# A change to a kernel

A Trainium2 kernel in raw Bass. Each change is traced through the code before it is run; then its result is given, and at the end why.

## The inputs

From the reference program:

~~~python
D_MODEL = 1024
BATCH = 1
SEQ = 512
DEPTH = 2
CTX_LEN = 256
GRID_W = 64
Q_BLOCK = 128
ROPE_THETA = 10000.0
EPS = 1e-6
F_GROUPS = 4
F_GROUP_DIM = 128
F_WIDTH = F_GROUPS * F_GROUP_DIM
MLA_HEADS = 8
MLA_Q_RANK = 256
MLA_KV_RANK = 256
MLA_NOPE_DIM = 64
MLA_ROPE_DIM = 32
MLA_QK_DIM = MLA_NOPE_DIM + MLA_ROPE_DIM
MLA_V_DIM = 64
MLA_WIDTH = MLA_HEADS * MLA_V_DIM
GQA_HEADS = 8
GQA_KV_HEADS = 2
GQA_GROUP = GQA_HEADS // GQA_KV_HEADS
GQA_HEAD_DIM = 64
GQA_WIDTH = GQA_HEADS * GQA_HEAD_DIM
GQA_KV_WIDTH = GQA_KV_HEADS * GQA_HEAD_DIM
N_BRANCHES = 3
D_FF = 4 * D_MODEL
N_MOD = 6
KV_COLS = MLA_KV_RANK + MLA_ROPE_DIM + 2 * GQA_KV_WIDTH
KV_SPLITS = (MLA_KV_RANK, MLA_KV_RANK + MLA_ROPE_DIM, MLA_KV_RANK + MLA_ROPE_DIM + GQA_KV_WIDTH)
REST_SPLITS = (F_WIDTH, F_WIDTH + MLA_Q_RANK, F_WIDTH + MLA_Q_RANK + GQA_WIDTH)
IN_COLS = KV_COLS + F_WIDTH + MLA_Q_RANK + GQA_WIDTH + N_BRANCHES * D_MODEL
HEAD_DIM = 64
N_A_LAYERS = DEPTH // 2
MEM_HEADS = 4
def setup_inputs(seed=0):
    out = dict(first_inputs(seed))
    for name, value in second_inputs(seed + 1).items():
        if name != "x":
            out[name + "_2"] = value
    return out
def setup_inputs(seed=0):
    import zlib
    import numpy as np
    out = dict(_drawn_inputs(seed))
    spreads = {}
    factors = {'ctx': 7.273,
     'b_ada': 4.072,
     'b_gate': 8.0,
     'mla_q_g': 8.0,
     'mla_kv_g': 8.0,
     'w_uq': 6.29,
     'w_uk': 6.879,
     'gqa_q_g': 8.0,
     'gqa_k_g': 8.0,
     'a_norm_2': 3.991,
     'a_q_norm_2': 8.0,
     'a_k_norm_2': 7.757,
     'a_lambda_q1_2': 3.689,
     'a_subln_2': 7.095,
     'kv_norm_2': 8.0,
     'b_norm_2': 8.0,
     'mem_norm_2': 8.0,
     'mem_q_norm_2': 8.0,
     'mem_k_norm_2': 8.0}
    for name, (base, spread) in spreads.items():
        noise = np.random.default_rng([zlib.crc32(name.encode()), seed]).standard_normal(out[name].shape)
        drawn = base * np.exp(spread * noise) if base else spread * noise
        out[name] = __import__('jax').numpy.asarray(drawn.astype(out[name].dtype))
    for name, factor in factors.items():
        out[name] = (out[name] * factor).astype(out[name].dtype)
    return out
~~~

## The kernel

This version passes the check below. Parts that the changes do not touch are left out, as marked.

~~~python
from collections import namedtuple
from contextlib import ExitStack, contextmanager
import itertools
from math import sqrt
import numpy as np
import concourse.bass as bass
from concourse import mybir
F32 = mybir.dt.float32
F32R = mybir.dt.float32r
I32 = mybir.dt.int32
ALU = mybir.AluOpType
ACT = mybir.ActivationFunctionType
# ... lines 13 to 17 left out
S, M = 512, 256
T = S + M
# ... lines 20 to 36 left out
SLOTS = 2
SLOT = 36 * P
# ... lines 39 to 52 left out
        self.sem, self.n = sem, 0
class Chain:
    def __init__(self, sem):
        self.sem, self.base, self.k = sem, 0, 0
# ... lines 57 to 78 left out
def build(nc, A, out):
    ctx = ExitStack()
    with ctx:
# ... lines 82 to 98 left out
        ring = [placed(f"ring{s}", SLOT) for s in range(SLOTS)]
        U = placed("U", 34128)
# ... lines 101 to 137 left out
        LO = [rounded_view(f"w_lo{s}", f"ring{s}", 0, SLOT) for s in range(SLOTS)]
        HT_LO = rounded_view("ht_lo", "HT", 0, KD, T)
        ring_full = [signal(f"ring_full{s}") for s in range(SLOTS)]
        mm_done = signal("mm_done")
        evac_done = signal("evac_done")
# ... lines 143 to 200 left out
        w_rounded = [signal(f"w_rounded{s}") for s in range(SLOTS)]
        w_split = [signal(f"w_split{s}") for s in range(SLOTS)]
# ... lines 203 to 211 left out
        def slot(s, k, n, at=0):
            return ring[s][:, at:at + k * n].rearrange("p (k n) -> p k n", n=n)
# ... lines 214 to 219 left out
        def split_operand(src, hi, lo, n):
            with block() as b:
                @b.scalar
                def _(act):
                    for k in range(KD):
                        act.activation(hi[:, k, 0:n], src[:, k, 0:n], ACT.Copy).then_inc(act_done.sem, 1)
                @b.vector
                def _(dve):
                    for k in range(KD):
                        dve.wait_ge(act_done.sem, act_done.n + k + 1)
                        last = dve.tensor_tensor(lo[:, k, 0:n], src[:, k, 0:n], hi[:, k, 0:n].bitcast(F32), ALU.subtract)
# ... lines 231 to 237 left out
        def first_loads(sp, wait):
            if at_stream[0] < len(streams):
                _, _, issue = streams[at_stream[0]]
                for s in range(SLOTS):
                    wait(s)
                    for d in issue(sp, s, s):
                        d.then_inc(ring_full[s].sem, 16)
        def gemm(G, mms, evac, depth, split=None, join=True, ready=None, loads=None, macs=None, behind=None, between=None):
            n, parts, issue = streams[at_stream[0]]
            at_stream[0] += 1
            with block(join) as b:
                @b.sync
                def _(sp):
                    for i in range(n // 2 - 1):
                        for s in range(SLOTS):
# ... lines 253 to 255 left out
                            for d in issue(sp, s, i * 2 + s + 2):
                                d.then_inc(ring_full[s].sem, 16)
# ... lines 258 to 266 left out
                def _(pe):
                    def body(i):
                        for s in range(SLOTS):
                            pe.wait_ge(ring_full[s].sem, i * (16 * parts) + ring_full[s].n + 16 * parts)
                            for g in range(G):
# ... lines 272 to 278 left out
                                for m, (bank, cols, pairs) in enumerate(mms(s, g, (s * G + g) % depth)):
                                    for k, (lhsT, rhs) in enumerate(pairs):
                                        piece = None
                                        if split and split[3] == 6 and m == 0 and k in (0, 12) and g < 3:
                                            piece = 2 * g + k // 12
                                        elif split and split[3] == 4 and g == 0 and k % 6 == 0:
                                            piece = k // 6
                                        if piece is not None:
                                            pe.wait_ge(w_split[s].sem, i * split[3] + (w_split[s].n + piece + 1))
# ... lines 288 to 292 left out
                if split:
# ... lines 294 to 296 left out
                    def splitter(eng):
                        def body(i):
                            for s in range(SLOTS):
# ... lines 300 to 302 left out
                                eng.wait_ge(ring_full[s].sem, i * (16 * parts) + ring_full[s].n + 16 * parts)
                                for q in range(pieces):
                                    piece = slice(q * cols[s] // pieces, (q + 1) * cols[s] // pieces)
                                    w, h = ring[s][:, piece], hi[s][:, piece]
# ... lines 307 to 310 left out
                                    if name[s] == "vector":
                                        eng.tensor_copy(h, w).then_inc(w_rounded[s].sem, 1)
                                    elif name[s] == "gpsimd":
                                        eng.tensor_tensor(h, w, one, ALU.mult).then_inc(w_rounded[s].sem, 1)
                                    eng.wait_ge(w_rounded[s].sem, i * pieces + (w_rounded[s].n + q + 1))
                                    eng.tensor_tensor(LO[s][:, piece], w, h.bitcast(F32),
                                                      ALU.subtract).then_inc(w_split[s].sem, 1)
# ... lines 318 to 327 left out
                    for s in range(SLOTS):
                        w_rounded[s].n += pieces * n // 2
                        w_split[s].n += pieces * n // 2
            for s in range(SLOTS):
                ring_full[s].n += 16 * parts * (n // 2)
# ... lines 333 to 374 left out
        def ada_first():
            with block(False) as b:
# ... lines 377 to 385 left out
                def _(dve):
                    dve.wait_ge(bias_turned.sem, 1)
                    turned = ps[:, 7, 0:DEPTH * 6 * KD].rearrange("p (l j) -> p l j", l=DEPTH)
                    for c in range(2):
                        for part in range(6):
                            js = slice(part * KD, (part + 1) * KD)
# ... lines 392 to 570 left out
        def gain_bias(dve, t):
            x = X[:, t, :]
            dve_chain.link(dve, dve.scalar_tensor_tensor(x, x, MV[:, t, 0:1], GB_ROWS[:, 0, :], ALU.subtract, ALU.mult))
# ... lines 574 to 581 left out
        def place_tile(act, p, l, part, t, bank):
            who = 0 if t < XT else 1
            tokens = slice(t * P, (t + 1) * P)
# ... lines 585 to 591 left out
            act.activation(HT_HI[:, :, tokens], HT[:, :, tokens], ACT.Copy).then_inc(hi_ready.sem, 1)
        def gain_tile(act, p, n, t, bank):
            tokens = slice(t * P, (t + 1) * P)
# ... lines 595 to 600 left out
            act.activation(HT_HI[:, :, tokens], HT[:, :, tokens], ACT.Copy).then_inc(hi_ready.sem, 1)
        def rest_tile(pool, p, t, n=None):
            tokens = slice(t * P, (t + 1) * P)
            pool.wait_ge(hi_ready.sem, p.hi + (t if n is None else n) + 1)
            pool.tensor_tensor(HT_LO[:, :, tokens], HT[:, :, tokens], HT_HI[:, :, tokens].bitcast(F32),
                               ALU.subtract).then_inc(ht_ready.sem, 1)
# ... lines 607 to 610 left out
        def first_ht():
            p = tile_pass(NT, NT)
            with block(False) as b:
                @b.vector
                def _(dve):
                    for t in range(NT):
# ... lines 617 to 621 left out
                        dve.tensor_scalar(XNS[:, t, :], X[:, t, :], MV[:, t, 0:1], RSTD[:, t:t + 1],
                                          ALU.subtract, ALU.mult).then_inc(xn_ready.sem, 1)
# ... lines 624 to 651 left out
        def project(nt, width, col, dst, join=True, ready=None, macs=None):
            def mms(s, g, d):
                tokens = slice(g * P, (g + 1) * P)
                return [(4 + d, width, [p for k in range(KD) for p in parts(HT_HI[:, k, tokens], HT_LO[:, k, tokens],
                                                                           *weight_parts(s, PROJECT_W, width, k, 0, width))])]
            def evac(b, n):
                @b.scalar
                def _(act):
                    def body(i):
                        for s in range(2):
                            for g in range(nt):
                                d = s * nt + g
                                act.wait_ge(mm_done.sem, i * (2 * nt) + mm_done.n + d + 1)
                                act.activation(dst[:, g, ds(i * (2 * width) + col + s * width, width)],
                                               ps[:, 4 + d % 4, 0:width], ACT.Copy).then_inc(evac_done.sem, 1)
# ... lines 667 to 681 left out
        def fourier(nt):
# ... lines 683 to 688 left out
            with block() as b:
# ... lines 690 to 721 left out
                def _(act):
                    def sums(i):
                        t0, n, toks, step, f = groups[i]
                        half = toks // 2
                        for trig in range(2):
                            src, to = ps[:, 2 * (i % 2) + trig], AB[i % 2][:, trig]
                            act.wait_ge(mm_done.sem, mm_done.n + sums_at(i, trig))
                            act.activation(to[:, 0:half + 1], src[:, 0:half + 1], ACT.Copy, scale=sqrt(step))
                            act.activation(to[:, half + 1:toks], src[:, half - 1:0:-1], ACT.Copy,
                                           scale=(1 - 2 * trig) * sqrt(step)).then_inc(evac_done.sem, 1)
                    def transform(i):
                        t0, n, toks, step, f = groups[i]
                        act.wait_ge(mm_done.sem, mm_done.n + transform_at(i))
                        act.activation(FT[:, f, t0 * P:t0 * P + toks], ps[:, 4 + i % 2, 0:toks],
                                       ACT.Copy).then_inc(evac_done.sem, 1)
# ... lines 737 to 758 left out
        def turn(dve, src, first, second, cos, sin, tmps, done=None):
# ... lines 760 to 764 left out
            dve.tensor_tensor(first, a, c, ALU.subtract)
# ... lines 766 to 804 left out
        def grouped_heads(dve, nt, nq):
# ... lines 806 to 813 left out
            for heads, src in ((KVH, kg), (H, qg)):
                for t in range(0, XT, 2):
                    two = src[:, t:t + 2]
                    turn(dve, src, two[:, :, :, 0:32], two[:, :, :, 32:64],
                         bc(rope[:, t:t + 2, 32:64], 2, heads), bc(rope[:, t:t + 2, 64:96], 2, heads),
                         tmp4(2, heads, 32, places=places))
        def transposes(jobs, stores=()):
            with block() as b:
# ... lines 822 to 831 left out
                def _(act):
                    for n, (srcs, evs) in enumerate(jobs):
# ... lines 834 to 836 left out
                        for dst, (r0, r1), (c0, c1), gain in evs:
                            src = ps[r0:r1, 2 * (n % 4):2 * (n % 4) + 2, :].rearrange("p a b -> p (a b)")[:, c0:c1]
                            last = (act.activation(dst, src, ACT.Copy) if gain is None
                                    else act.activation(dst, src, ACT.Copy, scale=gain) if isinstance(gain, float)
# ... lines 841 to 865 left out
        def up(nt, nq):
# ... lines 867 to 877 left out
            with block(False) as b:
                @b.tensor
                def _(pe):
                    for s in range(2):
                        pe.wait_ge(ring_full[s].sem, ring_full[s].n + 16 * parts)
# ... lines 883 to 888 left out
                def _(act):
                    for g, (pairs, cols, dst, gain) in enumerate(groups):
# ... lines 891 to 894 left out
                        (act.activation(dst, src, ACT.Copy) if gain is None else
                         act.activation(dst, src, ACT.Copy, scale=gain)).then_inc(evac_done.sem, 1)
                @b.sync
                def _(sp):
                    sp.wait_ge(mm_done.sem, mm_done.n + len(groups))
                    for d in streams[at_stream[0]][2](sp, 0, 0):
                        d.then_inc(ring_full[0].sem, 16)
                @b.vector
                def _(dve):
                    for i in range(HB - 1):
                        ones_row(dve, i)
                    for p in range(2):
                        ones = slice(HD, P) if p == 0 else slice(0, HD)
# ... lines 908 to 912 left out
                    for t in range(0, XT, 2):
                        dve.wait_ge(evac_done.sem, evac_done.n + 2 * t + 4)
                        two = qm[:, t:t + 2]
                        turn(dve, two, two[:, :, :, 64:80], two[:, :, :, 80:96], bc(rope[:, t:t + 2, 0:16], 2, H),
# ... lines 917 to 926 left out
            for s in range(2):
                ring_full[s].n += 16 * parts
# ... lines 929 to 939 left out
        PF = [ring[1][:, i * 512:(i + 1) * 512] for i in range(PB - 1)] + [view(at_pr + PB * 512, 512)]
# ... lines 941 to 953 left out
        def attend(l, nq):
# ... lines 955 to 989 left out
            times = sorted(
                [(at, 3, "piece", h, i) for at, h, i in piece_times] +
# ... lines 992 to 1004 left out
            prologue = early("piece", "maximum", "row")
# ... lines 1006 to 1009 left out
            with block(False) as b:
# ... lines 1011 to 1020 left out
                def _(pe):
                    def piece(h, i):
# ... lines 1023 to 1050 left out
                    def scores(g):
# ... lines 1052 to 1058 left out
                        for i in range(2 if j == 6 else 1):
                            t = XT + i if j == 6 else j
                            q = slice(S, T) if j == 6 else slice(0, S)
                            k = slice(t * P, (t + 1) * P)
# ... lines 1063 to 1070 left out
                    def values(g):
# ... lines 1072 to 1079 left out
                        for i in range(2 if j == 6 else 1):
                            t = XT + i if j == 6 else j
                            c = slice(i * M, (i + 1) * M) if j == 6 else slice(0, S)
# ... lines 1083 to 1096 left out
                    def turns(g):
                        for kind, h, i in due(g, "piece", "row"):
                            piece(h, i) if kind == "piece" else maxima_turned(h)
                    for n, (kind, h, i) in enumerate(prologue):
                        piece(h, i) if kind == "piece" else maximum(h, i) if kind == "maximum" else maxima_turned(h)
# ... lines 1102 to 1112 left out
                def _(act):
                    def piece(h, i):
# ... lines 1115 to 1117 left out
                        for what, tiles, at in piece_parts(h, i):
# ... lines 1119 to 1121 left out
                            last = act.activation(dst[0:w, c0:c1], src, ACT.Copy)
                            if not mla(h):
                                again = KL[kbuf(h)][0:HD] if what == "k" else QH[h % HB][HD:P]
                                last = act.activation(again[:, c0:c1], src, ACT.Copy)
                        last.then_inc(j_rounded.sem, 1)
                    def exponentials(g):
# ... lines 1128 to 1135 left out
                        act.activation(PH[g % PB][:, :], PF[g % PB], ACT.Copy).then_inc(p_rounded.sem, 1)
                    def inverse_sums(h, part):
                        r = h % 2 * HD
                        ones = slice(HD - r, P - r)
# ... lines 1140 to 1146 left out
                    for n, (kind, h, i) in enumerate(prologue):
                        if kind == "piece":
                            piece(h, i)
                        if (t := value_tile(n)) is not None:
                            past(act, mm_done, v_mm, t + 1)
                            act.activation(VF[:, t, :], ps[:, 5 + t % 3, :], ACT.Copy).then_inc(evac_done.sem, 1)
                    for g in range(AHEAD):
                        exponentials(g)
                    for g in range(LAST + 1):
                        exponentials(g + AHEAD)
                        for kind, h, i in due(g, "piece", "sums"):
                            piece(h, i) if kind == "piece" else inverse_sums(h, i)
                @b.vector
                def _(dve):
                    def piece_rest(h, i):
# ... lines 1162 to 1169 left out
                        for what, tiles, at in piece_parts(h, i):
# ... lines 1171 to 1175 left out
                            last = dve.tensor_tensor(lo[:, c0:c1], src[0:w], hi[0:w, c0:c1].bitcast(F32), ALU.subtract)
# ... lines 1177 to 1195 left out
                    def output(h, part):
                        r = h % 2 * HD
                        v, ones = slice(r, r + HD), slice(HD - r, P - r)
# ... lines 1199 to 1202 left out
                        dve_chain.link(dve, dve.scalar_tensor_tensor(rec[v], s, 2.0, rec[ones], ALU.subtract, ALU.mult))
# ... lines 1204 to 1227 left out
                def _(pool):
                    def rest(g):
# ... lines 1230 to 1235 left out
                        pool.tensor_tensor(PL[g % PB][:, :], PF[g % PB], PH[g % PB][:, :].bitcast(F32),
                                           ALU.subtract).then_inc(p_split.sem, 1)
                    def head_values(h, part):
# ... lines 1239 to 1242 left out
                        cols = slice(0, HD) if p == 0 else slice(HD, P)
# ... lines 1244 to 1248 left out
                        else:
                            pool.wait_ge(v_rounded.sem, vr_0 + n + 1)
                            pool.tensor_tensor(VB[p][:, :, cols], src, VA[p][:, :, cols].bitcast(F32),
                                               ALU.subtract).then_inc(v_split.sem, 1)
# ... lines 1253 to 1303 left out
        def gated(l, nq, macs):
# ... lines 1305 to 1353 left out
            def loads(sp, free):
                free(0)
                sp.dma_start(slot(0, KD, 512), rows(A["w_o"][l])[:, :, 0:512]).then_inc(ring_full[0].sem, 16)
# ... lines 1357 to 1366 left out
            for d in streams[at_stream[0]][2](nc.sync, 1, 1):
                d.then_inc(ring_full[1].sem, 16)
# ... lines 1369 to 1372 left out
            act_done.n += KD * G
            return G
        WO1 = view(at_att, KD, 512)
        SUMS = view(at_att + 4096, 2, 512)
        TIMES = ALPHA * ALPHA
        def wo_bank(l, t):
            return 4 + 2 * (t % 2 if l else 1 - t % 2)
        def mix_xn(l, t):
            return XN if t < 3 - l else view(at_att + 4096 + t % 2 * D + D, D)
        def mix_late(l):
            return {2: 2, 4: 3} if l else {3: 4, 6: 5}
        def mix_turn_bank(l, t):
            return wo_bank(l, t) if t in mix_late(l).values() else 2 * (t % 2)
        def mix_norm(l, nq, G, macs):
            order = ([(0, 0), (0, 1), (1, 0), (1, 1)] if l else [(0, 0), (1, 0), (0, 1), (1, 1)]) + [(t, h) for t in range(2, nq) for h in range(2)]
            place = {th: i for i, th in enumerate(order)}
            second = place[0, 1]
            late = mix_late(l).values()
            mixed, mixed_now = evac_done, evac_done.n
            p = tile_pass(nq, 2 * nq)
            wo_done, wo_taken = z_ready, z_taken
            with block(False) as b:
                @b.tensor
                def _(pe):
                    for i, (t, h) in enumerate(order):
                        if i == 0:
                            pe.wait_ge(ring_full[0].sem, ring_full[0].n + 16)
                            pe.wait_ge(mixed.sem, mixed_now - G + 3)
                        if i == 1:
                            pe.wait_ge(mixed.sem, mixed_now)
                        if i == second:
                            pe.wait_ge(wo_loaded.sem, wo_loaded.n + 16)
                        if i == 2:
                            macs.pe(pe, KD - 1)
                            macs.all_taken(pe)
                        if t >= 2:
                            pe.wait_ge(wo_taken.sem, wo_taken.n + place[t - 2, h] + 1)
                        w = WO1 if h else slot(0, KD, 512)
                        for k in range(KD):
                            last = pe.matmul(ps[:, wo_bank(l, t) + h, :], MIX[:, k, t * P:(t + 1) * P], w[:, k, :],
                                             start=(k == 0), stop=(k == KD - 1))
                        last.then_inc(wo_done.sem, 1)
                        if h == 0 and t >= 2:
                            turn_tile(pe, p, t - 2, mix_xn(l, t - 2), mix_turn_bank(l, t - 2))
                @b.vector
                def _(dve):
                    def residual(t, h):
                        i = place[t, h]
                        x = X[:, t, h * 512:(h + 1) * 512]
                        dve.wait_ge(wo_done.sem, wo_done.n + i + 1)
                        if t:
                            dve.wait_ge(wo_taken.sem, wo_taken.n + place[t - 1, h] + 1)
                        dve_chain.link(dve, dve.tensor_tensor(SUMS[:, h, :], ps[:, wo_bank(l, t) + h, :],
                                                              G_ROWS[:, 0 if t < XT else 1, h * 512:(h + 1) * 512], ALU.mult))
                        dve.scalar_tensor_tensor(x, x, ALPHA, SUMS[:, h, :], ALU.mult, ALU.add).then_inc(wo_taken.sem, 1)
                        return i
                    def norms(t, i):
                        dve.wait_ge(wo_taken.sem, wo_taken.n + i + 1)
                        spread(dve, p, t, EPS, 2 * t)
                        if t == 0:
                            dve.wait_ge(gb_scaled.sem, gb_scaled.n + 2)
                        gain_bias(dve, t)
                        spread(dve, p, t, TIMES * EPS, 2 * t + 1)
                        dve.tensor_scalar(SHIFT[:, t:t + 1], MV[:, t, 0:1], RSTD[:, t:t + 1], -1.0, ALU.mult,
                                          ALU.mult).then_inc(scales_ready.sem, 1)
                    dve.wait_ge(g_loaded.sem, g_loaded.n + 32)
                    dve.wait_ge(x_back.sem, x_back.n)
                    residual(0, 0)
                    if l == 0:
                        residual(1, 0)
                        macs.take(dve, KD - 1)
                        norms(0, residual(0, 1))
                    else:
                        i = residual(0, 1)
                        macs.take(dve, KD - 1)
                        norms(0, i)
                        residual(1, 0)
                    norms(1, residual(1, 1))
                    for t in range(2, nq):
                        residual(t, 0)
# ... lines 1453 to 1458 stand in the diff
                        if t >= 2:
                            place_tile(act, p, l, 3, t - 2, mix_turn_bank(l, t - 2))
                        root(act, p, t, 2 * t)
                        root(act, p, t, 2 * t + 1)
                        act.wait_ge(scales_ready.sem, scales_ready.n + t + 1)
                        if t in ((1,) if l else (1, 2, 5)):
# ... lines 1465 to 1493 stand in the diff
            return p, wo_done_at
# ... lines 1495 to 1500 stand in the diff
        W_HI = [rounded_view(f"w_hi{c}", "U", at, WN) for c, at in enumerate((at_a + 2 * CH * T, KD * T))]
        W_LO = [lo[:, 0:WN] for lo in LO]
        RELU = view(at_xn, 2, 512)
        PROD = [ring[c][:, WN:WN + 512] for c in range(2)]
        z_ready, z_taken = scores_ready, o_done
        def w1_chunk(sp, l, s, c):
            sp.dma_start(slot(s, KD, CH * P), rows(A["w1"][l])[:, :, c * CH * P:(c + 1) * CH * P]).then_inc(ring_full[s].sem, 16)
        def w2_chunk(sp, l, s, c, halves=1):
            n = CH // halves
            for i in range(halves):
                first = (c * CH + i * n) * P
                sp.dma_start(slot(s, n, D, i * n * D), A["w2"][l][first:first + n * P, :].rearrange(
                    "(k p) n -> p k n", k=n)).then_inc((late_full if i else ring_full[s]).sem, 16)
        def mlp(l, nq, mix, wo_done_at):
            halves = [(0, 512), (512, T)] if nq == NT else [(0, 512)]
            nh = len(halves)
            first_halves = [(c, c + 256) for c in range(0, nq * P, 256)]
            G, Z = CH * nh, 2 * nq
            def halves_of(c):
                return halves if c else first_halves
            def groups(c):
                return CH * len(halves_of(c))
            def at(c, g=0):
                return g + sum(groups(i) for i in range(c))
            h_ready, h_taken, a_ready = mm_done, evac_done, dve_done
            rounded, split = w_rounded, w_split
            next_w2, next_w1 = min(3, G // 2), 4
            W1, W2 = 0, 1
            LAST = CHUNKS - 1
            more = l + 1 < DEPTH
            late = mix_late(l)
            mem = [] if more else range(XT, NT)
            first = len(mem)
            p = tile_pass(nq + first, 2 * nq + first)
            xn = XN if more else view(32448, D)
            def half_of(i):
                return slice(i * WN // 2, (i + 1) * WN // 2)
            def weights(s, tile, n0, n1, w2):
                shape = "p (k n) -> p k n"
                width = D if w2 else CH * P
                hi = W_HI[s][:, :].rearrange(shape, n=width)[:, tile, n0:n1]
                lo = W_LO[s].rearrange(shape, n=width)[:, tile, n0:n1]
                return hi, lo
            with block(False) as b:
                @b.sync
                def _(sp):
                    sp.wait_ge(z_ready.sem, wo_done_at)
                    w1_chunk(sp, l, W1, 1)
                    sp.wait_ge(ht_ready.sem, mix.ht + nq)
                    sp.wait_ge(mac_stored.sem, mac_stored.n)
                    for who in range(2):
                        sp.dma_start(G_ROWS[:, who, :], mod_d[l, who, 5 * D:6 * D].partition_broadcast(P)
                                     ).then_inc(g_loaded.sem, 16)
                    for i, name in enumerate(("ln2_g", "ln2_b")):
                        sp.dma_start(GB_ROWS[:, i, :], A[name][l].partition_broadcast(P)).then_inc(gb_loaded.sem, 16)
                    for c in range(1, CHUNKS):
                        if c == 2 and not more:
                            second_loads(sp)
                        sp.wait_ge(h_ready.sem, h_ready.n + at(c))
                        if c > 1:
                            w1_chunk(sp, l, W1, c)
                            sp.wait_ge(z_ready.sem, z_ready.n + (c - 1) * Z)
                        w2_chunk(sp, l, W2, c - 1)
                    sp.wait_ge(h_ready.sem, h_ready.n + at(CHUNKS))
                    w2_chunk(sp, l, W1, LAST, 2)
                    first_loads(sp, lambda s: sp.wait_ge(z_ready.sem, z_ready.n + LAST * Z))
                if more:
                    small(l + 1, b)
                    b.sync(lambda sp: store_hi(sp, p))
                    @b.sync
                    def _(sp):
                        sp.dma_start(x_d, X[:, 0:XT, :]).then_inc(x_stored.sem, 16)
                @b.tensor
                def _(pe):
                    def hidden(c):
                        w = W1 if c else W2
                        pe.wait_ge(split[w].sem, split[w].n + c)
                        for g in range(groups(c)):
                            f, (c0, c1) = g % CH, halves_of(c)[g // CH]
                            if c == 0 and g in late:
# ... lines 1581 to 1638 left out
                def _(act):
# ... lines 1640 to 1644 left out
                    def round_(s, n, w=slice(0, WN)):
                        if n == CHUNKS:
                            act.wait_ge(late_full.sem, late_full.n + 16)
                        else:
                            act.wait_ge(ring_full[s].sem, ring_full[s].n + 16 * (n + 1))
                        act.activation(W_HI[s][:, w], ring[s][:, w], ACT.Copy).then_inc(rounded[s].sem, 1)
# ... lines 1651 to 1677 left out
                    for t in range(nq):
# ... lines 1679 to 1688 left out
                        else:
                            act.activation(xn, X[:, t, :], ACT.Copy, scale=RSTD[:, t:t + 1]).then_inc(xn_ready.sem, 1)
# ... lines 1691 to 1693 left out
                def _(dve):
                    def hidden(c, g):
# ... lines 1696 to 1701 left out
                        dve.tensor_tensor(lo, r, hi.bitcast(F32), ALU.subtract).then_inc(a_ready.sem, 1)
                    def rest(s, n, w=slice(0, WN)):
                        dve.wait_ge(rounded[s].sem, rounded[s].n + n + 1)
                        dve.tensor_tensor(W_LO[s][:, w], ring[s][:, w], W_HI[s][:, w].bitcast(F32),
                                          ALU.subtract).then_inc(split[s].sem, 1)
# ... lines 1707 to 1761 left out
            for s, n, halves in ((W1, CHUNKS, 2), (W2, LAST, 1)):
                rounded[s].n += n + halves - 1
                split[s].n += n + halves - 1
                ring_full[s].n += 16 * n
# ... lines 1766 to 1822 left out
        def second_angles(dve):
# ... lines 1824 to 1842 left out
            L(dve, dve.tensor_tensor(lam[:, 2:3], lam[:, 1:2], lam[:, 0:1], ALU.subtract))
# ... lines 1844 to 1863 left out
        def project2(tiles, width, src, dst, w_hi=None, join=True, ready=None, bank=0, behind=None, beside=None,
                     gain=None, by=("vector", "vector"), between=None):
            n0 = len(tiles)
            def mms(s, g, d):
                t = tiles[g]
                tokens = slice(t * P, (t + 1) * P)
# ... lines 1870 to 1875 left out
            def evac(b, n):
                @b.scalar
                def _(act):
                    def body(i):
                        for s in range(2):
                            for g in range(n0):
# ... lines 1882 to 1885 left out
                                act.activation(dst[:, g, ds(i * (2 * width) + s * width, width)],
                                               ps[:, bank + d % 4, 0:width], ACT.Copy).then_inc(evac_done.sem, 1)
# ... lines 1888 to 1890 left out
        def features(tiles, src, dst, func, w_hi, by="vector", beside=None, hi=None, lo=None, scale=1.0, join=True, gain=None,
                     ready=None, behind=None):
            def mms(s, g, d):
                return [(d, S, [p for k in range(KD) for p in parts(
                    *weight_parts(s, w_hi, tiles * P, k, g * P, (g + 1) * P), part_of(src[0], k, slice(0, S)), part_of(src[1], k, slice(0, S)))])]
            def evac(b, n):
# ... lines 1897 to 1907 left out
                if hi:
                    @b.gpsimd
                    def _(pool):
                        for g in range(2 * tiles):
                            pool.wait_ge(evac_done.sem, evac_done.n + g + 1)
                            pool.tensor_tensor(lo[:, g, :], dst[:, g, :], hi[g][:, :].bitcast(F32), ALU.subtract)
# ... lines 1914 to 1922 left out
        class HeadNorms:
# ... lines 1924 to 1933 left out
            def squares(self, dve, which):
                for i in which:
                    src, v = self.groups[i][0], self.sums[i]
                    for t in range(0, src.shape[1], 2):
                        two, sq = src[:, t:t + 2], self.spare(0, src[:, t:t + 2].shape[1:])
                        dve_chain.link(dve, dve.tensor_tensor(sq, two, two, ALU.mult))
# ... lines 1940 to 1972 left out
        class Out:
            order = [6, 7, 0, 1, 2, 3, 4, 5]
            def __init__(self, l):
                self.l = l
                at_stream[0] += 1
                self.full = [ring_full[i].n for i in range(2)]
                self.rounded = [w_rounded[i].n for i in range(2)]
                self.split = [w_split[i].n for i in range(2)]
                self.lo = [LO[i][:, 0:KD * 512].rearrange("p (k n) -> p k n", n=512) for i in range(2)]
                self.ready = {}
                for i in range(2):
                    ring_full[i].n += 16
                    w_rounded[i].n += KD
                    w_split[i].n += KD
            def round(self, act, i):
                act.wait_ge(ring_full[i].sem, self.full[i] + 16)
                for k in self.order:
                    act.activation(OUT_W[self.l][i][k][:, :], slot(i, KD, 512)[:, k, :], ACT.Copy).then_inc(w_rounded[i].sem, 1)
            def rest(self, dve, i):
                for n, k in enumerate(self.order):
                    dve.wait_ge(w_rounded[i].sem, self.rounded[i] + n + 1)
                    dve.tensor_tensor(self.lo[i][:, k, :], slot(i, KD, 512)[:, k, :], OUT_W[self.l][i][k][:, :].bitcast(F32),
                                      ALU.subtract).then_inc(w_split[i].sem, 1)
            def products(self, pe, i, t, k):
                tokens = slice(t * P, (t + 1) * P)
# ... lines 1998 to 2003 left out
            def first(self, pe, which):
                for n in which:
                    k = self.order[n]
                    pe.wait_ge(w_split[0].sem, self.split[0] + n + 1)
# ... lines 2008 to 2010 left out
            def finish(self, which, banks_read, entry=None):
                with block(entry is None) as b:
# ... lines 2013 to 2019 left out
                    def _(pe):
                        self.first(pe, which)
                        banks_read(pe)
                        pe.wait_ge(w_split[1].sem, self.split[1] + KD)
# ... lines 2024 to 2044 left out
        class Entry:
            def __init__(self):
                self.p = tile_pass(NT, NT)
                self.loaded = [ring_full[s].n + 16 for s in range(SLOTS)]
                self.split = w_split[0].n
                self.rounded = w_rounded[0].n
# ... lines 2051 to 2063 left out
            def place(self, act, t):
                act.wait_ge(turn_done.sem, self.p.turned + t + 1)
                tokens = slice(t * P, (t + 1) * P)
                four = [ps[:, self.bank(t) + i, :].rearrange("p (k n) -> p k n", n=P) for i in range(2)]
                if t < XT:
                    first = B_FIRST[:, :, tokens], B_NEXT[:, :, tokens]
                    act.activation(first[0], four[0], ACT.Copy)
                    act.activation(first[1], four[1][:, 0:2, :], ACT.Copy)
                    act.activation(B_LAST[:, :, tokens], four[1][:, 2:4, :], ACT.Copy)
                    for i in range(2):
                        last = act.activation(HT[:, 4 * i:4 * i + 4, tokens], four[i], ACT.Copy)
# ... lines 2075 to 2080 left out
            def rest(self, pool, t):
                pool.wait_ge(turn_taken.sem, self.p.taken + t + 1)
                tokens = slice(t * P, (t + 1) * P)
                x, lo = HT[:, :, tokens], HT_LO[:, :, tokens]
                if t < XT:
                    pool.tensor_tensor(lo[:, 0:4], x[:, 0:4], B_FIRST[:, :, tokens].bitcast(F32), ALU.subtract)
                    pool.tensor_tensor(lo[:, 4:6], x[:, 4:6], B_NEXT[:, :, tokens].bitcast(F32), ALU.subtract)
                    last = pool.tensor_tensor(lo[:, 6:8], x[:, 6:8], B_LAST[:, :, tokens].bitcast(F32), ALU.subtract)
                else:
                    last = pool.tensor_tensor(lo, x, MEM_HI[:, :, (t - XT) * P:(t - XT + 1) * P].bitcast(F32), ALU.subtract)
                last.then_inc(ht_ready.sem, 1)
            def scaled(self, pool, q):
                if q == 0:
                    pool.wait_ge(ring_full[0].sem, self.loaded[0])
                w = slot(0, KD, 384)[:, 2 * q:2 * q + 2, :]
                pool.tensor_tensor(w, w, bc(gains[:, 2, 2 * q:2 * q + 2], 2, 384), ALU.mult).then_inc(w_scaled.sem, 1)
            def weights_rounded(self, act, q):
                act.wait_ge(w_scaled.sem, q + 1)
                c = slice(q * 768, (q + 1) * 768)
                act.activation(B_W[0][:, c], ring[0][:, c], ACT.Copy).then_inc(w_rounded[0].sem, 1)
            def weights_rest(self, pool, q):
                pool.wait_ge(w_rounded[0].sem, self.rounded + q + 1)
                c = slice(q * 768, (q + 1) * 768)
                pool.tensor_tensor(LO[0][:, c], ring[0][:, c], B_W[0][:, c].bitcast(F32),
                                   ALU.subtract).then_inc(w_split[0].sem, 1)
# ... lines 2106 to 2136 left out
        def softmaxes(l, qm, out):
# ... lines 2138 to 2160 left out
            times = sorted(
                [(base[c] - 14, 3, "piece", c, 0) for c in range(C)] +
                [(base[c] - 13 if jobs[c].mem else base[c] - 12, 3, "piece", c, 1) for c in range(C)] +
# ... lines 2164 to 2200 left out
            def v_parts(c):
                w = jobs[c]
                if w.mem:
                    at = slice(0, HD) if w.head % 2 == 0 else slice(HD, P)
# ... lines 2205 to 2208 left out
            def mem_rows(c):
                r = jobs[c].head % 2 * HD
                return slice(r, r + HD), slice(HD - r, P - r)
            def chunk(c, of=OT2[l]):
                return of[:, 6 + jobs[c].head // 2 if jobs[c].mem else jobs[c].head, :]
            with block(False) as b:
# ... lines 2215 to 2226 left out
                def _(pe):
                    def piece(c, i):
# ... lines 2229 to 2251 left out
                    def scores(g):
# ... lines 2253 to 2258 left out
                        x, k, o = c % LINES, slice(j * P, (j + 1) * P), ps[:, 1 + g % 2, c0:S]
# ... lines 2260 to 2294 left out
                    for n, (kind, c, i) in enumerate(early("piece", "maximum", "row")):
                        if n == 2:
                            pe.wait_ge(ones_ready.sem, ones_ready.n + 1)
                        piece(c, i) if kind == "piece" else maximum(c, i) if kind == "maximum" else maxima_turned(c)
                    for g in range(AHEAD):
                        scores(g)
                    for g in range(END):
                        scores(g + AHEAD)
                        for kind, c, i in due(g, "piece", "row"):
                            piece(c, i) if kind == "piece" else maxima_turned(c)
# ... lines 2305 to 2315 left out
                def _(act):
                    def piece(c, i):
# ... lines 2318 to 2320 left out
                        act.activation((kh if i else qh)[x][0:HD, 0:n], src, ACT.Copy)
                        again = kl[x][0:HD, 0:n] if i else qh[x][HD:P, 0:n]
                        act.activation(again, src, ACT.Copy).then_inc(j_rounded.sem, 1)
# ... lines 2324 to 2330 left out
                    def values_rounded(c):
# ... lines 2332 to 2334 left out
                        act.activation(hi, src, ACT.Copy).then_inc(v_rounded.sem, 1)
# ... lines 2336 to 2352 left out
                    for kind, c, i in early("piece", "v hi"):
                        if kind == "v hi":
                            act.wait_ge(ones_ready.sem, ones_ready.n + 1)
                        piece(c, i) if kind == "piece" else values_rounded(c)
                    for g in range(AHEAD):
                        exponentials(g)
                    for g in range(END):
# ... lines 2360 to 2362 left out
                        for kind, c, i in due(g, "piece", "v hi", "sums", "root"):
                            if kind == "piece":
                                piece(c, i)
# ... lines 2366 to 2372 left out
                def _(dve):
                    def piece_rest(c, i):
# ... lines 2375 to 2379 left out
                        dve.tensor_tensor(lo, src, hi.bitcast(F32), ALU.subtract).then_inc(j_split.sem, 1)
# ... lines 2381 to 2433 left out
                    for p in range(2):
                        ones = slice(HD, P) if p == 0 else slice(0, HD)
# ... lines 2436 to 2459 left out
                def _(pool):
                    def rest(g):
# ... lines 2462 to 2465 left out
                        pool.tensor_tensor(P2L[g % PB][:, 0:n], P2F[g % PB][:, 0:n], P2H[g % PB][:, 0:n].bitcast(F32),
                                           ALU.subtract).then_inc(p_split.sem, 1)
                    def work(kind, c, h):
                        if kind == "v lo":
                            src, hi, lo = v_parts(c)
                            pool.wait_ge(v_rounded.sem, vr_0 + v_index[c] + 1)
                            pool.tensor_tensor(lo, src, hi.bitcast(F32), ALU.subtract).then_inc(v_split.sem, 1)
# ... lines 2473 to 2477 left out
                        elif kind == "y rest":
                            pool.wait_ge(y_cast.sem, y_cast.n + h + 1)
                            pool.tensor_tensor(chunk(c, Y2L[l]), chunk(c), chunk(c, Y2H[l]).bitcast(F32),
                                               ALU.subtract).then_inc(y_split.sem, 1)
# ... lines 2482 to 2532 left out
        def sticks(out):
# ... lines 2534 to 2545 left out
            with block(False) as b:
                @b.tensor
                def _(pe):
                    def products(u, bank, end):
                        pair = u // UP
                        for i, s in enumerate(kinds[u % UP]):
                            k, q = slice(s.block * P, (s.block + 1) * P), slice(s.block * P, S)
                            for n in range(3):
                                for h in range(2):
                                    r = slice(h * HD, (h + 1) * HD)
# ... lines 2556 to 2587 left out
                    def values(u):
# ... lines 2589 to 2596 left out
                        for h in range(2):
                            hi, lo = EH[u % EB][:, h, :], EL[u % EB][:, h, :]
                            vh, vl = VSH[pair % 2][h], VSL[pair % 2][h]
                            for i, s in enumerate(kinds[u % UP]):
                                c = slice(s.at, s.at + S - s.block * P)
# ... lines 2602 to 2638 left out
                def _(dve):
# ... lines 2640 to 2650 left out
                    def pair_values(pair):
# ... lines 2652 to 2654 left out
                        for i in range(2):
                            c = slice(i * HD, (i + 1) * HD)
                            src, hi = V2[:, :, pair * P + i * HD:pair * P + (i + 1) * HD], VSH[pair % 2][i][:, :, c]
                            dve_chain.link(dve, dve.tensor_copy(hi, src))
                            last = dve.tensor_tensor(VSL[pair % 2][i][:, :, c], src, hi.bitcast(F32), ALU.subtract)
# ... lines 2660 to 2668 left out
                    for p in range(2):
                        for i in range(2):
                            zero = bc(cst[:, 1:2].to_broadcast([P, XT]), 2, HD)
                            c = slice((1 - i) * HD, (2 - i) * HD)
# ... lines 2673 to 2686 left out
                def _(pool):
                    def softplus_rest(u):
# ... lines 2689 to 2692 left out
                        pool.tensor_tensor(SPL[u % SPB][:, :, 0:n], SPF[u % SPB][:, :, 0:n],
                                           SPH[u % SPB][:, :, 0:n].bitcast(F32), ALU.subtract).then_inc(sp_split.sem, 1)
                    def rest(u):
                        n = size(u)
                        pool.wait_ge(p_cast.sem, pc_0 + u + 1)
                        pool.tensor_tensor(EL[u % EB][:, :, 0:n], EF[u % EB][:, :, 0:n],
                                           EH[u % EB][:, :, 0:n].bitcast(F32), ALU.subtract).then_inc(p_split.sem, 1)
                    def output_rest(pair):
                        pool.wait_ge(y_cast.sem, y_cast.n + pair + 1)
                        pool.tensor_tensor(Y2L[1][:, pair, :], ot[:, pair, :], Y2H[1][:, pair, :].bitcast(F32),
                                           ALU.subtract).then_inc(y_split.sem, 1)
# ... lines 2704 to 2717 left out
        def second_block():
# ... lines 2719 to 2756 left out
            features(3, split_b, K6, ACT.Copy, B_W, hi=K6H, lo=K6L, gain=2, join=False, ready=mem_placed)
# ... lines 2758 to 2772 left out
            features(3, split_b, Q6, ACT.Copy, B_W, beside=beside, hi=Q6H, lo=Q6L, scale=HD ** -0.5, gain=3, join=False,
# ... lines 2774 to 2823 left out
        def memory_and_queries(split_b, entry):
            def mms(s, g, d):
                if s == 0:
                    t, c = XT + g % 2, g // 2 * 256
                    m = slice((g % 2) * P, (g % 2 + 1) * P)
                    return [(d, 256, [p for k in range(KD) for p in parts(
                        MEM_HI[:, k, m], MEM_LO[:, k, m], *weight_parts(0, B_W, 512, k, c, c + 256))])]
                tokens = slice(g * P, (g + 1) * P)
# ... lines 2832 to 2834 left out
            def evac(b, n):
                @b.scalar
                def _(act):
                    for s in range(2):
                        for g in range(4):
                            act.wait_ge(mm_done.sem, mm_done.n + s * 4 + g + 1)
                            dst = QM2[:, g, :] if s else MK[1][:, g % 2, g // 2 * 256:g // 2 * 256 + 256]
                            act.activation(dst, ps[:, g, 0:256], ACT.Copy).then_inc(evac_done.sem, 1)
# ... lines 2843 to 2851 left out
        def normed_heads(tiles, src, dst, w_hi, memory):
# ... lines 2853 to 2866 left out
            with block(False) as b:
                @b.scalar
                def _(act):
                    act.wait_ge(ring_full[0].sem, ring_full[0].n + 16)
                    for q in range(4):
                        piece = slice(q * tiles * 2 * P, (q + 1) * tiles * 2 * P)
                        act.activation(w_hi[0][:, piece], ring[0][:, piece], ACT.Copy).then_inc(w_rounded[0].sem, 1)
# ... lines 2874 to 2958 left out
~~~

## The check

Each version is built for the chip and then run in the instruction-level simulator with its race detector on. The run must end, and the outputs must be finite and agree with the reference within bounds. A version can fail by a data race, a semaphore race, a deadlock, NaN or inf, wrong values, a read of memory that it has not written, or a refusal by the build. The simulator fills memory that was never written with NaN and refuses most reads of bytes that still belong to an earlier tile.

## Change 1, to the kernel above

~~~diff
--- before.py
+++ after.py
@@ -1453,6 +1453,11 @@
                         norms(t, residual(t, 1))
                 @b.scalar
                 def _(act):
+                    act.wait_ge(mixed.sem, mixed_now)
+                    act.wait_ge(ring_full[1].sem, ring_full[1].n + 16)
+                    for q in range(W_PIECES // 2):
+                        two = slice(q * 2 * WN // W_PIECES, (q + 1) * 2 * WN // W_PIECES)
+                        act.activation(W_HI[1][:, two], ring[1][:, two], ACT.Copy).then_inc(w_rounded[1].sem, 1)
                     for t in range(nq):
                         if t == 2:
                             macs.all_taken(act)
@@ -1465,29 +1470,28 @@
                             act.wait_ge(turn_done.sem, p.turned + (4 if t == 5 else t))
                         act.activation(mix_xn(l, t), X[:, t, :], ACT.Identity, scale=RSTD[:, t:t + 1],
                                        bias=SHIFT[:, t:t + 1]).then_inc(xn_ready.sem, 1)
-                        if t == 1:
-                            act.wait_ge(ring_full[1].sem, ring_full[1].n + 16)
-                            act.activation(W_HI[1][:, :], ring[1][:, 0:WN], ACT.Copy).then_inc(w_rounded[1].sem, 1)
                 @b.gpsimd
                 def _(pool):
                     pool.wait_ge(gb_loaded.sem, gb_loaded.n + 32)
                     for i in range(2):
                         pool.tensor_scalar(GB_ROWS[:, i, :], GB_ROWS[:, i, :], ALPHA, None, ALU.mult).then_inc(gb_scaled.sem, 1)
+                    for q in range(W_PIECES):
+                        piece = slice(q * WN // W_PIECES, (q + 1) * WN // W_PIECES)
+                        pool.wait_ge(w_rounded[1].sem, w_rounded[1].n + q // 2 + 1)
+                        last = pool.tensor_tensor(W_LO[1][:, piece], ring[1][:, piece], W_HI[1][:, piece].bitcast(F32),
+                                                  ALU.subtract)
+                    last.then_inc(w_split[1].sem, 1)
                     for t in range(nq):
                         if t not in late:
                             rest_tile(pool, p, t)
-                        if t == 0:
-                            pool.wait_ge(w_rounded[1].sem, w_rounded[1].n + 1)
-                            pool.tensor_tensor(W_LO[1], ring[1][:, 0:WN], W_HI[1][:, :].bitcast(F32),
-                                               ALU.subtract).then_inc(w_split[1].sem, 1)
             wo_done_at = wo_done.n + 2 * nq
             scales_ready.n += nq
             for sg in (ring_full[0], ring_full[1], wo_loaded):
                 sg.n += 16
             for sg in (wo_done, wo_taken):
                 sg.n += 2 * nq
-            for sg in (w_rounded[1], w_split[1]):
-                sg.n += 1
+            w_rounded[1].n += W_PIECES // 2
+            w_split[1].n += 1
             g_loaded.n += 32
             gb_loaded.n += 32
             gb_scaled.n += 2
@@ -1495,6 +1499,7 @@
         CH = 4
         CHUNKS = DFF // (CH * P)
         WN = KD * CH * P
+        W_PIECES = 8
         at_a = at_xn + D
         A_HI = [rounded_view(f"a_hi{c}", "U", at, CH, T) for c, at in enumerate((at_a, 0))]
         A_LO = [rounded_view(f"a_lo{c}", "U", at, CH, T) for c, at in enumerate((at_a + CH * T, CH * T))]
~~~

### Trace

1. Hunks in order.
   - Scalar queue of `mix_norm`, head: new waits on `mixed` (`evac_done`) and `ring_full[1]`. Then four copies `ring[1]` → `W_HI[1]`, each incrementing `w_rounded[1]`.
   - Scalar loop: the `t == 1` wait and single full-width copy are removed.
   - Pool: eight subtractions into `W_LO[1]` now stand before the tile loop, with one `w_split[1]` increment on the last. The `t == 0` block is removed.
   - Counts: `w_rounded[1].n` grows by `W_PIECES // 2`, `w_split[1].n` by 1.
   - New constant: `W_PIECES = 8`.

2. Names and shapes. `WN = KD * CH * P` is 8·4·128 = 4096, and a slot holds 36·128 = 4608 columns. `W_PIECES`, `WN`, `W_HI` and `W_LO` stand after the body of `mix_norm`. The old body already used `W_HI`, `WN` and `W_LO` the same way, so they are resolved when the function is called. `W_PIECES` sits beside `WN` in that scope and is bound at the same moment.

3. Slices. On ScalarE, `two` is `q*2*4096//8`, so q=0 gives 0:1024, q=1 1024:2048, q=3 3072:4096. On Pool, `piece` is 512 wide: q=0 gives 0:512, q=4 2048:2560, q=7 3584:4096. Both loops cover 0:4096 exactly, inside the slot and inside the 4096-wide `W_HI[1]`.

4. Does Pool subtract before the rounded half exists? `LO` is a rounded view of `ring{s}` at offset 0, so the subtraction overwrites the source in place. With base w, Pool waits w+1 for q=0,1, w+2 for q=2,3, w+3 for q=4,5 and w+4 for q=6,7. Copy 0 raises w+1 and covers 0:1024, which contains pieces 0 and 1. Copy 3 raises w+4 and covers 3072:4096, containing pieces 6 and 7. ScalarE is strict FIFO and only this queue raises the count here, so w+k means copies 0 to k−1 are complete. Each piece's source has then been read and its high part written. The in-place write of 0:512 touches no column that copy 1 still reads.

5. Does the single `w_split[1]` increment cover all eight pieces? The Trainium skill's GPSIMD reference says a Q7 core begins the next instruction only after finishing its own share, and that an instruction completes when all eight cores have drained their writes. The last subtraction's completion thus implies every core finished its shares of pieces 0 to 6. No piece reads what a previous one wrote, and every core stays on its own partitions. The stale read across cores that the page warns of has no cross-partition read here to act on.

6. Consumers in `mlp`. `hidden(0)` uses `w = W2 = 1` and waits `split[w].n + 0`. After the new bookkeeping this is old base + 1, the value of the one increment. By then Pool has observed w+4, so `W_HI[1]` is complete as well. Later `rest` waits `rounded[s].n + n + 1`, whose base is now w+4: the four increments match `W_PIECES // 2 = 4`. A base left at +1 would let it through early, but the diff changes that line.

7. The removed block held the `ring_full[1].n + 16` wait, and the same wait now stands before the first copy. The load is issued at the end of `gated` by `nc.sync`, before this block. Its `ring_full[1].n += 16` is in the counts after the block, as before. Reads of the slot are ordered after the landing of the data.

8. Deadlock? ScalarE first waits `mixed_now`, all evacuations of `gated`. PE waits the same number at i == 1, so it must be reached by work outside this block. The load needs nothing printed from this block; the waits in lines 1357 to 1366 are left out. Pool waits `gb_loaded` and then the four ScalarE copies, which need nothing from Pool. DVE's `norms(0)` waits `gb_scaled + 2`, raised before Pool's new loop. `scales_ready` and tile work follow without a cycle.

9. Is `W_HI[1]`'s region free so much earlier? It is U columns 6144:10240. Previously its write followed `scales_ready + 2`, and so both residuals of tiles 0 and 1 and `macs.take(dve, KD - 1)`. Now only `mixed_now` and the load precede it. `MIX`, `WO1` and `SUMS` are all used for t ≥ 2 too, while the old copy ran at t == 1; they cannot share those bytes in a passing version.

10. What could be live only up to t == 1? Operands of `gated` are one candidate. PE reads them before the products whose evacuation raises `evac_done`, and the matmuls complete in order, so the new `act.wait_ge(mixed.sem, mixed_now)` closes these reads. The macs' buffers are the other candidate: `macs.take` may now run after the copy. Their placement is left out. The old ScalarE code waited `macs.all_taken(act)` only at t == 2, after the old copy, but DVE's order also implied the last take. This remains unseen, and no printed line places macs data in that range.

11. `XN` overlap? `mix_xn(l, 0)` is `XN`, written by ScalarE after the copies now instead of before. `mix_xn(l, 1)` is `XN` too, and PE turns it for tile 1 when it reaches t=3, possibly after the old copy, so it was not in that range either. The tiles from `3 - l` on use other views beyond `at_att + 4096`, outside it by the same argument.

12. Moving `rest_tile(0)` later. It waits `p.hi + 1`, and `ht_ready` still receives one increment per non-late tile in the same order. The copies and subtractions are SBUF-only with fp32 sources and rounded outputs, the same operand kinds as before. No PSUM bank is added.

13. Weighing. Counts, piece coverage and in-place order close. The riskiest access is the early write of `W_HI[1]`, closed for `gated` operands by the added `mixed_now` wait. The residual doubt is the unseen macs placement, which would show as a data race. The forecast is that the version passes.

Verdict before the run: it passes the check (chance of passing: 82 in 100).

### Result

The version passed the check. It also gave the right result on a Trainium2 chip.

## Why change 1 passed

A near version failed with a data race:

~~~text
RaceCondition: Single-core race (core 0)
WRITE(w_hi1_88) without proper synchronization with prior op READ(U) which is DVE instruction #772, but this WRITE is only synchronized with DVE instructions through #763.
Prior Instruction I-7939 : DVE TensorTensor wait:S[evac_done]>=169 out=[dt.float32@U_set+29376:[[34128, 128], [1, 256]]] in=[dt.float32@U_set+9216:[[34128, 128], [1, 256]], dt.float32@ps_set+512:[[4096, 128], [1, 256]]] op=AluOpType.mult  update:S[evac_done]++1
[cut]
~~~

From that version to this one:

~~~diff
--- before.py
+++ after.py
@@ -1454,4 +1454,5 @@
                 @b.scalar
                 def _(act):
+                    act.wait_ge(mixed.sem, mixed_now)
                     act.wait_ge(ring_full[1].sem, ring_full[1].n + 16)
                     for q in range(W_PIECES // 2):
~~~

The weak place is how early the scalar queue now writes `W_HI[1]`. It starts at `KD * T` = 8·768 = 6144 in U and runs 4096 elements, to 10240.

The near version's message shows a DVE `mult` reading 256 elements at `U_set+9216`, inside that range, with a PSUM operand, and raising `evac_done`. This is likely an evacuation of `gated`. The write to `w_hi1` was ordered with DVE only through #763, but the read is #772. The near version had just the `ring_full[1]` wait before the copies, and the landing of that load says nothing of later DVE reads.

The line that differs, `act.wait_ge(mixed.sem, mixed_now)`, closes it. `mixed` is `evac_done` and `mixed_now` its count at the entry to `mix_norm`, so the read that raises it is complete before the first copy.

The kernel before the change made this write at `t == 1`, behind `scales_ready.n + t + 1`, which DVE raises after its residuals.

The rule comes from the message and the code: an overwrite must be ordered behind the last reader, for instance by a wait on a count that the reader raises. The subtractions follow the copies by `w_rounded[1].n + q // 2 + 1`, and consumers see one `w_split[1]` increment after all eight. The version passed the check and was right on the chip.

The trace in hindsight. Steps 9 and 10 decided it: they place `W_HI[1]` at 6144:10240 and name the `mixed_now` wait as the line that closes it. Step 10 is incomplete: it speaks of operands that PE reads before the evacuation, while the message shows the endangered reader to be a DVE multiply that itself raises `evac_done`, likely the evacuation, which the same wait covers directly. The recount agrees: four copies of 1024, eight subtractions of 512, base plus 4 and plus 1. Step 10 left the placement of the macs' data open and step 11 rested on an unprinted `at_att`; the simulator's pass finds no race from either, and step 8's doubt over lines left out ends with a run that finished.

To carry over. When a write into a shared buffer is moved ahead of waits that used to precede it, find the last reader of those bytes on every engine, elementwise evacuations included, and a remaining wait that orders the write behind this reader, such as one that this reader's own increment satisfies; here a wait for the source's load does not cover the destination.
